# A change to a kernel

A Trainium2 kernel in raw Bass. Each change is traced through the code before it is run; then its result is given, and at the end why.

## The inputs

From the reference program:

~~~python
D_MODEL = 1024
BATCH = 1
SEQ = 512
DEPTH = 2
N_MEM = 256
N_EVEN = (DEPTH + 1) // 2
N_ODD = DEPTH // 2
ALPHA = (2.0 * DEPTH) ** 0.25
BETA = (8.0 * DEPTH) ** -0.25
LN_EPS = 1e-5
NEG = -1e30
POOL_WIDTH = D_MODEL // 2
POOL_WINDOWS = (2, 4, 8, 16)
POOL_GROUP = POOL_WIDTH // len(POOL_WINDOWS)
NSA_HEADS = 8
NSA_KV_HEADS = 2
NSA_HEAD_DIM = (D_MODEL // 2) // NSA_HEADS
NSA_GROUP = NSA_HEADS // NSA_KV_HEADS
CMP_BLOCK = 32
CMP_STRIDE = 16
SEL_BLOCK = 64
SEL_COUNT = 16
WINDOW = 512
Q_BLOCK = 128
N_BRANCH = 3
FORCE_SCORE = 1e4
ROPE_THETA = 500000.0
ROT_DIM = NSA_HEAD_DIM // 4
Q_WIDTH = NSA_HEADS * NSA_HEAD_DIM
KV_WIDTH = NSA_KV_HEADS * NSA_HEAD_DIM
GATE_WIDTH = NSA_HEADS * N_BRANCH
EVEN_SPLITS = (POOL_WIDTH, Q_WIDTH, GATE_WIDTH) + (KV_WIDTH,) * (2 * N_BRANCH)
EVEN_IN_WIDTH = sum(EVEN_SPLITS)
RNN_WIDTH = 1280
RNN_BLOCKS = 10
RNN_BLOCK_W = RNN_WIDTH // RNN_BLOCKS
CONV_WIDTH = 4
LRU_C = 8.0
X_HEADS = 4
X_HEAD_DIM = D_MODEL // X_HEADS
~~~

The reference program's inputs, by name, type and shape:

~~~text
x: float32 [1, 512, 1024]
mem: float32 [1, 256, 1024]
positions: int32 [1, 512]
e_w_in: float32 [1, 1024, 1816]
e_pool_w: float32 [1, 4, 128, 128]
e_pool_scale: float32 [1, 512]
e_cmp_pos_k: float32 [1, 32, 64]
e_cmp_pos_v: float32 [1, 32, 64]
e_cmp_wk: float32 [1, 2048, 64]
e_cmp_wv: float32 [1, 2048, 64]
e_w_out: float32 [1, 1024, 1024]
o_w_in: float32 [1, 1024, 2560]
o_conv_w: float32 [1, 4, 1280]
o_conv_b: float32 [1, 1280]
o_wa: float32 [1, 10, 128, 128]
o_ba: float32 [1, 1280]
o_wx: float32 [1, 10, 128, 128]
o_bx: float32 [1, 1280]
o_lambda: float32 [1, 1280]
o_w_out: float32 [1, 1280, 1024]
x_wq: float32 [2, 1024, 1024]
x_wkv: float32 [2, 1024, 2048]
x_wo: float32 [2, 1024, 1024]
f_w_up: float32 [2, 1024, 5632]
f_w_down: float32 [2, 2816, 1024]
ln_g: float32 [2, 3, 1024]
ln_b: float32 [2, 3, 1024]
~~~

## The kernel

This version passes the check below. Parts that the changes do not touch are left out, as marked.

~~~python
from contextlib import ExitStack
import numpy as np
import concourse.bass as bass
from concourse import mybir
F32 = mybir.dt.float32
F32R = mybir.dt.float32r
BF16 = mybir.dt.bfloat16
I32 = mybir.dt.int32
ALU = mybir.AluOpType
ACT = mybir.ActivationFunctionType
AX = mybir.AxisListType
P = 128
D = 1024
KT = D // P
SEQ = 512
TT = SEQ // P
MEM = 256
MT = MEM // P
DEPTH = 2
# ... lines 20 to 23 left out
HEADS, KV_HEADS, HD = 8, 2, 64
GROUP = HEADS // KV_HEADS
GATES = HEADS * 3
CMP_BLOCK, CMP_STRIDE = 32, 16
# ... lines 28 to 30 left out
RNN = 1280
RT = RNN // P
# ... lines 33 to 36 left out
CONV = 4
COLS = 512
BANK = 512
RING = 4
# ... lines 41 to 51 left out
V_CONVW = V_PSCALE + 4
# ... lines 53 to 56 left out
V_END = V_LAM + RT
# ... lines 58 to 61 left out
def shape_constants():
# ... lines 63 to 75 left out
    c[:, C_SEL:C_SEL + KT] = row[:, None] % KT == np.arange(KT)
    c[:, C_LOW] = row // KT % 2
    c[:, C_LOW + 1] = 1 - 2 * c[:, C_LOW]
    return c
def plan_groups():
    g = [("x0", 0, 4, 4), ("x1", 0, 4, 4), ("small", 0, 1, 0)]
    g += [("ein0", KT, 4, 0), ("tm", 0, 4, 4), ("ein1", KT, 4, 0), ("ein2", KT, 4, 0), ("ein3", KT, 3, 0)]
# ... lines 83 to 107 stand in the diff
CHUNK0 = {name: sum(k for _, k, _, _ in PLAN[:i]) for name, i in INDEX.items()}
ACT_BEFORE = {name: sum(a for _, _, a, _ in PLAN[:i]) for name, i in INDEX.items()}
DVE_BEFORE = {name: sum(v for _, _, _, v in PLAN[:i]) for name, i in INDEX.items()}
ACT_AFTER = {name: ACT_BEFORE[name] + PLAN[i][2] for name, i in INDEX.items()}
DVE_AFTER = {name: DVE_BEFORE[name] + PLAN[i][3] for name, i in INDEX.items()}
# ... lines 113 to 118 stand in the diff
UNITS = [u for qb in range(TT) for u in
         [(qb, "cmp", 0, HEADS)] + [(qb, b, hh, UNIT_HEADS[qb]) for b in ("sel", "win")
                                    for hh in range(0, HEADS, UNIT_HEADS[qb])]]
GATE_OF = {"cmp": 0, "sel": 1, "win": 2}
# ... lines 123 to 125 left out
    qb, b, _, heads = UNITS[u]
    return [(kb, r) for kb in range(1 if b == "cmp" else qb + 1) for r in range(heads)]
assert all(4 < len(unit_blocks(u)) <= 8 for u in range(len(UNITS)))
def hybrid_trunk(nc, a, out):
    ctx = ExitStack()
    with ctx:
        def at(name, shape, dt, offset):
            return nc.alloc_sbuf_tensor_at(name, shape, dt, offset=offset)
# ... lines 134 to 139 left out
        x_res, _ = place("x_res", [P, TT, D], F32)
        fm_hi, _ = place("fm_hi", [P, KT, SEQ], F32R)
        fm_lo, _ = place("fm_lo", [P, KT, SEQ], F32R)
        w_raw, _ = place("w_raw", [P, RING, COLS], F32)
        w_hi, _ = place("w_hi", [P, RING, COLS], F32R)
        w_lo, _ = place("w_lo", [P, RING, COLS], F32R)
        k_mem, _ = place("k_mem", [P, KT, MEM], F32)
        v_mem, o_v = place("v_mem", [P, MT, D], F32)
        consts, _ = place("consts", [P, C_END], F32)
        chan, _ = place("chan", [P, V_END], F32)
        ident_b, _ = place("ident_b", [P, P], BF16)
        causal_b, _ = place("causal_b", [P, P], BF16)
        cmask_b, _ = place("cmask_b", [P, TT, 32], BF16)
        stats, _ = place("stats", [P, TT, 2, 6], F32)
        mv, _ = place("mv", [P, TT, 2], F32)
        lnc, _ = place("lnc", [P, 4, TT], F32)
        negmax, _ = place("negmax", [P, 2, HEADS], F32)
        rowsum, _ = place("rowsum", [P, 2, HEADS], F32)
        weight, _ = place("weight", [P, 2, HEADS], F32)
        gates, _ = place("gates", [P, TT, GATES], F32)
        kcT, _ = place("kcT", [P, KV_HEADS, NCMP], F32)
        vc_tok, _ = place("vc_tok", [NCMP, KV_HEADS * HD], F32)
        trig, _ = place("trig", [P, 2, TT + 1, HALF], F32)
        lru_c, _ = place("lru_c", [P, 2, RT], F32)
        bias_sel, _ = place("bias_sel", [2 * KT, KT], F32R)
        ln_g, o_ln = place("ln_g", [P, D], F32)
        ln_b, _ = place("ln_b", [P, D], F32)
        bias_raw, _ = place("bias_raw", [2 * KT, P], F32)
        bias_hi, _ = place("bias_hi", [2 * KT, P], F32R)
        bias_rows, _ = place("bias_rows", [2 * KT, P], F32R)
        cur[0] = o_ln + 10 * 2 * P * 4
        m0 = cur[0]
        mem_hi, _ = place("mem_hi", [P, KT, MEM], F32R)
        mem_lo, _ = place("mem_lo", [P, KT, MEM], F32R)
        G = cur[0]
# ... lines 175 to 195 left out
        cmp_w = at("cmp_w", [P, 2, CMP_BLOCK, HD], F32, G + 73728)
        gateT = at("gateT", [GATES, SEQ], F32, o_v)
        raw_cmp = at("raw_cmp", [P, 2, SEQ], F32, o_v + 2048)
        mem_tok = at("mem_tok", [P, MT, D], F32, G)
        rows_posk = at("rows_posk", [CMP_BLOCK, 2, HD], F32, G + 8192)
        rows_posv = at("rows_posv", [CMP_BLOCK, 2, HD], F32, G + 8704)
        rows_ps = at("rows_ps", [4, P], F32, G + 9216)
        rows_rg = at("rows_rg", [V_END - V_CONVW, P], F32, G + 9728)
# ... lines 204 to 209 stand in the diff
        silu = at("silu", [P, 2, SEQ], F32, o_v)
        gf = at("gf", [P, 2, SEQ], F32, o_v + 4096)
        R = m0
        x_pad = at("x_pad", [P, 2, 4, CONV - 1 + SEQ], F32, R)
# ... lines 214 to 216 left out
        h = at("h", [P, RT, SEQ], F32, R + 16512 + 3 * 8192)
# ... lines 218 to 228 left out
        ps = ctx.enter_context(nc.psum_tensor("ps", [P, 8, BANK], F32))
        def sem(name):
            return ctx.enter_context(nc.semaphore(name))
        w_landed = [sem(f"w_landed{i}") for i in range(RING)]
        s_x = [sem(f"s_x{t}") for t in range(TT)]
        s_consts, s_mem, s_rows, s_pos = sem("s_consts"), sem("s_mem"), sem("s_rows"), sem("s_pos")
        s_cmpw, s_poolw, s_lnp, s_wgates, s_posb = sem("s_cmpw"), sem("s_poolw"), sem("s_lnp"), sem("s_wgates"), sem("s_posb")
# ... lines 236 to 242 stand in the diff
        pooled_ready, q_ready, kdup_ready, rawpos_ready = sem("pooled_ready"), sem("q_ready"), sem("kdup_ready"), sem("rawpos_ready")
        q_rotated, q_hi_ready = sem("q_rotated"), sem("q_hi_ready")
        kcdup_ready = sem("kcdup_ready")
        scored, maxed, exped = sem("scored"), sem("maxed"), sem("exped")
        pt_a = sem("pt_a")
        turned, pt_d, summed, pv_done, o_evac, o_ready = sem("turned"), sem("pt_d"), sem("summed"), sem("pv_done"), sem("o_evac"), sem("o_ready")
        x_scored, x_maxed, x_exped, x_scaled = sem("x_scored"), sem("x_maxed"), sem("x_exped"), sem("x_scaled")
        x_turned, xpt_d, xpt_a = sem("x_turned"), sem("xpt_d"), sem("xpt_a")
        ln_var, ln_sd, ln_coef, x_ready = sem("ln_var"), sem("ln_sd"), sem("ln_coef"), sem("x_ready")
        tile_turned, x_whole, x_whole_pool = sem("tile_turned"), sem("x_whole"), sem("x_whole_pool")
        bias_ready = sem("bias_ready")
        g_hi_ready, g_ready = sem("g_hi_ready"), sem("g_ready")
        conv_ready, ta_ready, m2_ready, mult_ready, h_ready = sem("conv_ready"), sem("ta_ready"), sem("m2_ready"), sem("mult_ready"), sem("h_ready")
        y_full, y_hi_ready, y_ready = sem("y_full"), sem("y_hi_ready"), sem("y_ready")
        sp_ready, sp_exp, lru_ready, pads_ready, keep_ready = sem("sp_ready"), sem("sp_exp"), sem("lru_ready"), sem("pads_ready"), sem("keep_ready")
        block = ctx.enter_context(nc.Block())
# ... lines 259 to 292 left out
        CHUNKS = list(chunk_sources())
# ... lines 294 to 298 left out
        WIDTH = [sum(n for _, _, n in pieces) for pieces in CHUNKS]
# ... lines 300 to 304 left out
        def _(sp):
            sp.dma_start(consts[:, :], a["consts"]).then_inc(s_consts, 16)
            for t in range(TT):
                sp.dma_start(x_res[:, t, :], a["x"][0, t * P:(t + 1) * P, :]).then_inc(s_x[t], 16)
            def weights(first, last):
                for c in range(first, last):
                    if c >= RING:
                        sp.wait_ge(w_split, c - RING + 1)
                    for src, o, n in CHUNKS[c]:
                        sp.dma_start(w_raw[:, c % RING, o:o + n], src).then_inc(w_landed[c % RING], 16)
            def ln_params(l, i):
                sp.dma_start(ln_g[:, :], a["ln_g"][l, i].partition_broadcast(P)).then_inc(s_lnp, 16)
                sp.dma_start(ln_b[:, :], a["ln_b"][l, i].partition_broadcast(P)).then_inc(s_lnp, 16)
                for half in (0, 1):
                    sp.dma_start(bias_raw[half * KT:(half + 1) * KT, :],
                                 a["ln_b"][l, i].rearrange("(k p) -> k p", p=P)).then_inc(s_lnp, 16)
# ... lines 321 to 326 left out
            sp.dma_start(mem_tok[:, :, :], a["mem"][0].rearrange("(t p) d -> p t d", p=P)).then_inc(s_mem, 16)
# ... lines 328 to 354 left out
            weights(CHUNK0["q1_1"], CHUNK0["up1_1"])
            sp.wait_ge(x_whole, TT * 5)
            ln_params(1, 2)
            weights(CHUNK0["up1_1"], len(CHUNKS))
            for t in range(TT):
                if t < TT - 1:
                    sp.wait_ge(x_whole_pool, t + 1)
                else:
# ... lines 363 to 387 stand in the diff
            else:
                eng.wait_ge(filled, TURNED[name])
        def probs_of(u, r):
            n = unit_width(u)
            return probs[:, u % 2, r * n:(r + 1) * n]
        def bank(name, j):
            return ps[:, 4 * (INDEX[name] % 2) + j, :]
        def x_halves(l):
            return 4 * (INDEX[f"q{l}_0"] % 2), 4 * (INDEX[f"q{l}_1"] % 2)
        def fm_target(tile_hi, name, j):
            t, k = 2 * int(name[-1] if name != "tm" else 0) + j // 2, 4 * (j % 2)
# ... lines 399 to 404 stand in the diff
                i = INDEX[name]
                if i >= 2:
                    before = PLAN[i - 2][0]
                    evacuated(before)
                return 4 * (i % 2)
            def evacuated(name):
                if ACT_AFTER[name]:
# ... lines 412 to 423 stand in the diff
                b0 = begin(name)
                for i, t in enumerate(tiles):
                    for k in range(KT):
                        last = turn(ps[:, b0 + 2 * i + k // 4, (k % 4) * P:(k % 4 + 1) * P], tok[:, t, k * P:(k + 1) * P])
                last.then_inc(filled, 1)
            fm = (fm_hi, fm_lo)
            mem = (mem_hi, mem_lo)
            def product(name, act, tokens, feature_major, col0=(0, P, 2 * P, 3 * P), ready=None, order=None, early=0):
                b0, steps = 4 * (INDEX[name] % 2) if early else begin(name), PLAN[INDEX[name]][1]
                hi, lo = act
                for k in range(steps):
                    c = CHUNK0[name] + k
                    s, n = c % RING, WIDTH[c]
                    pe.wait_ge(w_split, c + 1)
                    if ready:
                        ready(k)
                    kk = order[k] if order else k
                    nb = len(col0) if feature_major else tokens // P
                    for j in range(nb):
                        if feature_major:
                            w = [w_[:, s, col0[j]:col0[j] + P] for w_ in (w_hi, w_lo)]
                            if k < early:
                                last = passes(ps[:, b0 + j, tokens // 2:tokens], k, steps, w,
                                              [x_[:, kk, tokens // 2:tokens] for x_ in (hi, lo)], True, clear=False)
                            else:
                                last = passes(ps[:, b0 + j, :tokens], k, steps, w, (hi[:, kk, :], lo[:, kk, :]), True)
                        else:
                            x = [x_[:, kk, j * P:(j + 1) * P] for x_ in (hi, lo)]
                            last = passes(ps[:, b0 + j, :n], k, steps, (w_hi[:, s, :n], w_lo[:, s, :n]), x, False)
                    last.then_inc(w_used, 1)
# ... lines 454 to 460 left out
            b0 = begin("small")
            pe.wait_ge(s_rows, 16 * 10)
# ... lines 463 to 465 left out
            turn(ps[:, b0, V_CONVW:V_END], rows_rg[:, :], V_END - V_CONVW).then_inc(filled, 1)
# ... lines 467 to 474 left out
            b0 = begin("mix")
# ... lines 476 to 481 left out
            for n in (0, 1):
                b0 = begin(f"tq{n}")
# ... lines 484 to 488 left out
            b0 = begin("tk")
# ... lines 490 to 496 left out
            b0 = begin("cmp")
            pe.wait_ge(rawpos_ready, 4)
            pe.wait_ge(s_cmpw, 64)
            for n in (0, 1):
                for g in range(KV_HEADS):
                    half = slice(g * HD, (g + 1) * HD)
# ... lines 503 to 510 left out
            b0 = begin("tkc")
# ... lines 512 to 517 left out
            def scores(u):
                qb, b, h0, heads = UNITS[u]
                b0 = 2 * (u % 2)
# ... lines 521 to 525 left out
                for hh in range(h0, h0 + heads):
                    c0 = (hh - h0) // 2 * unit_width(u)
                    q, g, bank_ = qT[:, hh, qb * P:(qb + 1) * P], hh // GROUP, b0 + hh % 2
                    if b == "cmp":
                        last = nc.tensor.matmul(ps[:, bank_, c0:c0 + NCMP], q.bitcast(F32), kcT[:, g, :], start=False, stop=True,
                                                skip_group_check=True)
# ... lines 532 to 580 left out
            b0 = 4 * (INDEX["to"] % 2)
            for t in range(TT):
                for k in range(4):
                    last = turn(ps[:, b0 + t, k * P:(k + 1) * P], o_tok[:, t, k * P:(k + 1) * P])
            last.then_inc(filled, 1)
# ... lines 586 to 592 stand in the diff
                        first, tiles, _, _ = RG_SETS[n]
                        pe.wait_ge(s_wgates, 32)
                        pe.wait_ge(conv_ready, sum(s[1] for s in RG_SETS[:n + 1]))
                        for i, kind in enumerate(("ra", "ia")):
                            b0 = begin(f"{kind}{n}") if (n, i) != (2, 1) else b0 + tiles
                            for j in range(tiles):
                                last = nc.tensor.matmul(ps[:, b0 + j, :], w_gates[:, i, first + j, :], h[:, first + j, :],
# ... lines 600 to 613 left out
                def early_half(name, k0, k1):
                    b0 = 4 * (INDEX[name] % 2)
                    for k in range(k0, k1):
                        c = CHUNK0[name] + k
                        pe.wait_ge(w_split, c + 1)
                        for j in range(4):
                            w = [w_[:, c % RING, j * P:(j + 1) * P] for w_ in (w_hi, w_lo)]
                            passes(ps[:, b0 + j, :SEQ // 2], k, KT, w, [x_[:, k, :SEQ // 2] for x_ in fm], True)
                def turn_normed(i, following):
                    v = 3 * l + i
                    pe.wait_ge(bias_ready, v + 1)
# ... lines 625 to 630 stand in the diff
                            for kk in range(4):
                                k = 4 * half + kk
                                nc.tensor.matmul(dst[:, kk * P:(kk + 1) * P], x_res[:, t, k * P:(k + 1) * P], ident,
                                                 start=(kk == 0), stop=False, is_transpose=True, skip_group_check=True)
                            last = nc.tensor.matmul(dst.rearrange("p (k s) -> p k s", s=P), bias_rows[:, :],
# ... lines 636 to 647 stand in the diff
                def x_scores(u, heads):
                    for r in heads:
                        for k in (0, 1):
                            last = nc.tensor.matmul(ps[:, sb + 2 * (u % 2) + r // 2, (r % 2) * MEM:(r % 2 + 1) * MEM],
# ... lines 652 to 696 left out
                    last = x_weigh(sb, j, 2 + j // 2, 0, TT)
                last.then_inc(filled, 1)
                product(f"wo{l}_0", fm, SEQ, False, ready=lambda k: evacuated(f"xo{l}_{k // 4}") if k % 4 == 0 else None)
# ... lines 700 to 715 stand in the diff
            def settle(ins):
                chain[0] += 1
                ins.then_inc(a_chain, 1)
                act.wait_ge(a_chain, chain[0])
            rounded = [0]
            def round_weights(last):
                for c in range(rounded[0], min(last, len(CHUNKS))):
                    s, n = c % RING, WIDTH[c]
                    act.wait_ge(w_landed[s], LANDED[c])
                    if c >= RING:
                        act.wait_ge(w_used, c - RING + 1)
                    nc.scalar.activation(w_hi[:, s, :n], w_raw[:, s, :n], ACT.Copy).then_inc(w_rounded, 1)
                rounded[0] = max(rounded[0], last)
# ... lines 729 to 731 left out
            def filled_by(name):
                round_weights(CHUNK0[name] + PLAN[INDEX[name]][1] + RING - 1)
                group_filled(act, name)
# ... lines 735 to 738 left out
            def copy_turned(name, hi, j):
                nc.scalar.activation(fm_target(hi, name, j), quarter(bank(name, j)), ACT.Copy).then_inc(evac_a, 1)
            def keys_evac(l, n):
                filled_by(f"k{l}_{n}")
                for j in range(4):
                    nc.scalar.activation(k_mem[:, 4 * n + j, :], bank(f"k{l}_{n}", j)[:, :MEM], ACT.Copy).then_inc(evac_a, 1)
# ... lines 745 to 749 left out
            nc.scalar.activation(chan[:, :], bank("small", 0)[:, 0:V_END], ACT.Copy).then_inc(evac_a, 1)
# ... lines 751 to 757 left out
            for j in range(4):
                nc.scalar.activation(pool_in[:, j, PAD:], bank("ein0", j), ACT.Copy).then_inc(evac_a, 1)
            turn_evac("tm", mem_hi)
            filled_by("ein1")
            for j in range(4):
                nc.scalar.activation(q_tok[:, j, :, 1, :].bitcast(F32), bank("ein1", j).rearrange("p (h d) -> p h d", d=HD), ACT.Copy, scale=HD ** -0.5).then_inc(evac_a, 1)
            filled_by("ein2")
            for j in range(4):
                nc.scalar.activation(kv_tok[:, j, :], bank("ein2", j), ACT.Copy).then_inc(evac_a, 1)
            for t in range(TT):
                act.wait_ge(q_rotated, t + 1)
                nc.scalar.activation(q_tok[:, t, :, 0, :], q_tok[:, t, :, 1, :].bitcast(F32), ACT.Copy).then_inc(q_hi_ready, 1)
            filled_by("ein3")
            nc.scalar.activation(gateT[:, :], bank("ein3", 0)[0:GATES, :], ACT.Sigmoid).then_inc(evac_a, 1)
            for n in (0, 1):
                nc.scalar.activation(raw_cmp[:, n, :], bank("ein3", 1 + n), ACT.Copy).then_inc(evac_a, 1)
# ... lines 774 to 778 left out
            for n in (0, 1):
                filled_by(f"tq{n}")
                for j in (0, 1):
                    nc.scalar.activation(qT[:, 4 * n + j, :], bank(f"tq{n}", j), ACT.Copy).then_inc(evac_a, 1)
            filled_by("tk")
            for j in range(4):
                nc.scalar.activation(kT_hi[:, j // 2, j % 2, :], bank("tk", j), ACT.Copy).then_inc(evac_a, 1)
            filled_by("cmp")
            b0 = 4 * (INDEX["cmp"] % 2)
            cmp_banks = ps[0:NCMP, b0:b0 + 2, :]
            nc.scalar.activation(kc_tok[:, :, :], cmp_banks[:, :, 0:HD], ACT.Copy).then_inc(evac_a, 1)
            nc.scalar.activation(vc_tok[:, :].rearrange("n (g d) -> n g d", d=HD), cmp_banks[:, :, HD:2 * HD], ACT.Copy).then_inc(evac_a, 1)
            nc.scalar.activation(gates[:, :, :].rearrange("p t c -> p (t c)"), bank("cmp", 2)[:, 0:TT * GATES], ACT.Copy).then_inc(evac_a, 1)
            keys_evac(0, 1)
            filled_by("tkc")
            for g in range(KV_HEADS):
                nc.scalar.activation(kcT[:, g, :], bank("tkc", g)[:, 0:NCMP], ACT.Copy).then_inc(evac_a, 1)
# ... lines 796 to 804 left out
            def turned_copy(u):
                n, m = NCMP if UNITS[u][1] == "cmp" else P, len(unit_blocks(u)) - 4
                act.wait_ge(turned, 2 * u + 2)
                nc.scalar.activation(probsT[0:n, u % 2, 4:4 + m, :].rearrange("p b q -> p (b q)"), ps[0:n, 5, 0:m * P],
                                     ACT.Copy).then_inc(pt_a, 1)
# ... lines 810 to 813 left out
                if u + 2 < len(UNITS):
                    act.wait_ge(summed, u + 1)
                    exps(u + 2)
# ... lines 817 to 858 stand in the diff
                    def gelus(n):
                        first, tiles, name = GATE_SETS[n]
                        filled_by(name)
                        for j in range(tiles):
                            nc.scalar.activation(gelu[:, first + j, :], bank(name, j), ACT.Gelu_apprx_tanh).then_inc(evac_a, 1)
                    def y_rounded(n, meanwhile):
                        first, tiles, _ = GATE_SETS[n]
                        for j in range(tiles):
                            i = sum(s[1] for s in GATE_SETS[:n]) + j
                            act.wait_ge(y_full, i + 1)
                            nc.scalar.activation(y_hi[:, first + j, :], h[:, first + j, :], ACT.Copy).then_inc(y_hi_ready, 1)
# ... lines 870 to 873 left out
                    def x_evac(n):
# ... lines 875 to 879 left out
                        for j in range(tiles):
                            nc.scalar.activation(x_pad[:, n % 2, j, CONV - 1:], bank(name, b + j), ACT.Copy).then_inc(evac_a, 1)
                    def decays(n, meanwhile):
# ... lines 883 to 896 left out
                        act.wait_ge(evac_a, ACT_BEFORE[f"ra{n}"] + tiles)
# ... lines 898 to 921 left out
                    multipliers(1, "oin3")
                    gelus(1)
                    decays(2, "oin4")
                    y_rounded(1, "oin4")
# ... lines 926 to 932 stand in the diff
                        nc.scalar.activation(q_x[:, 4 * n + j, :], bank(f"q{l}_{n}", j), ACT.Copy, scale=X_HD ** -0.5).then_inc(evac_a, 1)
                def x_exps(u):
                    v = l * TT + u
                    act.wait_ge(x_maxed, v + 1)
                    if u >= 2:
                        act.wait_ge(x_turned, MT * (v - 1))
                    for r in range(X_HEADS):
                        c0 = (r % 2) * MEM
# ... lines 941 to 943 left out
                def x_copy(u):
                    act.wait_ge(x_turned, MT * (l * TT + u) + 2)
                    nc.scalar.activation(pxT[:, 1, :, u * P:(u + 1) * P], quarter(ps[:, x_halves(l)[1] + 2 * (u % 2) + 1, :]), ACT.Copy).then_inc(xpt_a, 1)
# ... lines 947 to 952 left out
                x_copy(2)
                x_copy(3)
                for n in (0, 1):
# ... lines 956 to 962 stand in the diff
                    for j in (0, 1):
                        if n:
                            act.wait_ge(evac_d, DVE_BEFORE[name] - 1 + j)
                        nc.scalar.activation(silu[:, j, :], bank(name, j), ACT.Silu).then_inc(evac_a, 1)
                    for j in (0, 1):
# ... lines 968 to 974 stand in the diff
            def settle(ins):
                chain[0] += 1
                ins.then_inc(d_chain, 1)
                dve.wait_ge(d_chain, chain[0])
            def low_part(lo, full, hi, done):
                nc.vector.tensor_tensor(lo, full, hi.bitcast(F32), ALU.subtract).then_inc(done, 1)
            def turn_evac(name, hi, lo):
                for j in range(4):
                    dve.wait_ge(evac_a, ACT_BEFORE[name] + j + 1)
                    low_part(fm_target(lo, name, j), quarter(bank(name, j)), fm_target(hi, name, j), evac_d)
            dve.wait_ge(s_consts, 16)
            nc.vector.tensor_copy(ident_b[:, :], consts[:, C_ID:C_ID + P]).then_inc(tables_ready, 1)
# ... lines 987 to 1014 left out
            nc.vector.tensor_scalar(ang[:, 1, :], ang[:, 1, :], -1.0, np.pi / 2, ALU.mult, ALU.add).then_inc(ang_ready, 1)
# ... lines 1016 to 1037 left out
            for g, win in enumerate(WINDOWS):
                dve.wait_ge(evac_a, ACT_BEFORE["ein0"] + g + 1)
# ... lines 1040 to 1124 left out
            for u, (qb, b, h0, heads) in enumerate(UNITS):
                n = NCMP if b == "cmp" else P
                dve.wait_ge(turned, 2 * u + 1)
                nc.vector.tensor_copy(probsT[0:n, u % 2, 0:4, :].rearrange("p b q -> p (b q)"), ps[0:n, 4, :]).then_inc(pt_d, 1)
# ... lines 1129 to 1144 left out
                else:
# ... lines 1146 to 1148 left out
                    nc.vector.tensor_tensor(dst, dst, o_tmp[:, 0:heads * HD], ALU.add).then_inc(o_ready, 1)
                    dve.wait_ge(o_ready, added)
            for t in range(TT):
                dve.wait_ge(evac_a, ACT_BEFORE["to"] + t + 1)
                low_part(fm_lo[:, 4:8, t * P:(t + 1) * P], quarter(bank("to", t)), fm_hi[:, 4:8, t * P:(t + 1) * P], evac_d)
            def add_residual(n, name, t):
# ... lines 1155 to 1157 left out
                nc.vector.scalar_tensor_tensor(out=xs, in0=xs, scalar=ALPHA, in1=bank(name, t), op0=ALU.mult,
                                               op1=ALU.add).then_inc(evac_d, 1)
            def half_stats(n, name, t):
                dve.wait_ge(evac_d, DVE_BEFORE[name] + t + 1)
                return nc.vector.bn_stats(stats[:, t, n, :], x_res[:, t, 512 * n:512 * (n + 1)])
            whole = [0]
            def norm(l, i, names):
                v = 3 * l + i
                group_filled(dve, names[0])
                for t in range(TT):
                    add_residual(0, names[0], t)
                for t in range(TT):
                    half_stats(0, names[0], t)
                dve.wait_ge(s_lnp, 64 * (v + 1))
                settle(nc.vector.tensor_copy(bias_hi[:, :], bias_raw[:, :]))
                rows = slice(0, 2 * KT)
                settle(nc.vector.tensor_scalar(bias_raw[:, :], bias_raw[:, :], consts[rows, C_LOW:C_LOW + 1], None, ALU.mult))
                nc.vector.scalar_tensor_tensor(out=bias_rows[:, :], in0=bias_hi[:, :].bitcast(F32), scalar=consts[rows, C_LOW + 1:C_LOW + 2],
                                               in1=bias_raw[:, :], op0=ALU.mult, op1=ALU.add).then_inc(bias_ready, 1)
                group_filled(dve, names[1])
# ... lines 1178 to 1184 stand in the diff
                for t in range(TT):
                    if t + 1 < TT:
                        add_residual(1, names[1], t + 1)
                    settle(nc.vector.bn_aggr(mv[:, t, :], stats[:, t, :, :].rearrange("p a b -> p (a b)")))
                    nc.vector.tensor_scalar(lnc[:, 0, t:t + 1], mv[:, t, 1:2], EPS, None, ALU.add).then_inc(ln_var, 1)
                    settle(nc.vector.scalar_tensor_tensor(out=x_res[:, t, :], in0=x_res[:, t, :], scalar=mv[:, t, 0:1], in1=ln_g[:, :],
                                                          op0=ALU.subtract, op1=ALU.mult))
                    dve.wait_ge(ln_sd, TT * v + t + 1)
# ... lines 1193 to 1200 stand in the diff
                    dve.wait_ge(x_ready, TT * (v + 1))
                    bias(TT - 1)
                else:
                    for t in (range(TT - 1, TT) if l else range(TT)):
                        turned_low(t)
                    for t in range(TT):
                        bias(t)
                    whole[0] += TT
            for l in range(DEPTH):
# ... lines 1210 to 1215 stand in the diff
                    settle(nc.vector.tensor_scalar(keep[:, :], keep[:, :], 0.0, None, ALU.not_equal))
                    def conv(n):
                        first, tiles, name, b = RG_SETS[n]
                        for j in range(tiles):
                            dve.wait_ge(evac_a, ACT_BEFORE[name] + b + j + 1)
                            cw = lambda k: chan[:, V_CONVW + k * RT + first + j:V_CONVW + k * RT + first + j + 1]
                            settle(nc.vector.tensor_scalar(h[:, first + j, :], x_pad[:, n % 2, j, 0:SEQ], cw(0),
                                                           chan[:, V_CONVB + first + j:V_CONVB + first + j + 1], ALU.mult, ALU.add))
# ... lines 1224 to 1229 left out
                    def multipliers_squared(n):
# ... lines 1231 to 1233 left out
                        for j in range(tiles):
# ... lines 1235 to 1241 left out
                            nc.vector.scalar_tensor_tensor(out=tm[:, j, :], in0=a_sq[:, :], scalar=1.0, in1=tm[:, j, :],
                                                           op0=ALU.add, op1=ALU.mult).then_inc(m2_ready, 1)
                            dve.wait_ge(m2_ready, done + j + 1)
                    def recurrence(n):
                        first, tiles, _, _ = RG_SETS[n]
                        done = sum(s[1] for s in RG_SETS[:n])
                        for j in range(tiles):
# ... lines 1249 to 1251 left out
                            nc.vector.tensor_tensor_scan(h[:, first + j, :], a_, i_, 0.0, ALU.mult, ALU.add).then_inc(h_ready, 1)
                        dve.wait_ge(h_ready, done + tiles)
                    def y_tile(n, j):
                        first, _, name = GATE_SETS[n]
                        dve.wait_ge(evac_a, ACT_BEFORE[name] + j + 1)
# ... lines 1257 to 1286 left out
                def x_max(u):
                    dve.wait_ge(x_scored, l * TT + u + 1)
                    b0 = x_halves(l)[0] + 2 * (u % 2)
# ... lines 1290 to 1349 left out
~~~

## The check

Each version is built for the chip and then run in the instruction-level simulator with its race detector on. The run must end, and the outputs must be finite and agree with the reference within bounds. A version can fail by a data race, a semaphore race, a deadlock, NaN or inf, wrong values, a read of memory that it has not written, or a refusal by the build. The simulator fills memory that was never written with NaN and refuses most reads of bytes that still belong to an earlier tile.

## Change 1, to the kernel above

~~~diff
--- before.py
+++ after.py
@@ -83,25 +83,26 @@
     g += [("k0_0", KT, 4, 0), ("mix", 0, 4, 4), ("tq0", 0, 2, 2), ("tq1", 0, 2, 2), ("tk", 0, 4, 4), ("cmp", 0, 3, 0), ("k0_1", KT, 4, 0), ("tkc", 0, 2, 0)]
     g += [("attn", 0, 0, 0), ("to", 0, 4, 4)]
     g += [("eout0", KT, 0, 4), ("eout1", KT, 0, 4)]
-    g += [("v0_0", KT, 2, 0), ("v0_1", KT, 2, 0)]
+    def norm(l, i, fillers=(None, None)):
+        groups = [(f"ln{l}{i}_0", 0, 8, 0), (f"ln{l}{i}_1", 0, 6, 2)] if l else [(f"ln{l}{i}_0", 0, 4, 4), (f"ln{l}{i}_1", 0, 4, 4)]
+        return [f for f in fillers[:1] if f] + groups + [f for f in fillers[1:] if f]
     for l in range(DEPTH):
         if l:
             g += [("oin0", KT, 4, 0), ("oin1", KT, 4, 0), ("ra0", 0, 4, 0), ("ia0", 0, 4, 0)]
             g += [("oin2", KT, 4, 0), ("ra1", 0, 4, 0), ("ia1", 0, 4, 0)]
             g += [("oin3", KT, 4, 0), ("ra2", 0, 4, 0), ("oin4", KT, 4, 0)]
             g += [("oout0", RT, 0, 4), ("oout1", RT, 0, 4)]
-        g += [(f"ln{l}0_0", 0, 4, 4), (f"ln{l}0_1", 0, 4, 4)]
+            g += norm(1, 0)
+        else:
+            g += norm(0, 0, (("v0_0", KT, 2, 0), ("v0_1", KT, 2, 0)))
         g += [(f"q{l}_0", KT, 4, 0), (f"q{l}_1", KT, 4, 0), (f"xattn{l}", 0, 0, 0)]
         g += [(f"xo{l}_0", 0, 4, 4), (f"xo{l}_1", 0, 4, 4)]
         g += [(f"wo{l}_0", KT, 0, 4), (f"wo{l}_1", KT, 0, 4)]
-        if l == 0:
-            g += [("k1_0", KT, 4, 0), ("k1_1", KT, 4, 0)]
-        g += [(f"ln{l}1_0", 0, 4, 4), (f"ln{l}1_1", 0, 4, 4)]
+        g += norm(l, 1) if l else norm(0, 1, (("k1_0", KT, 4, 0), ("k1_1", KT, 4, 0)))
         g += [(f"up{l}_{n}", KT, 2, 2) for n in range(FT // 2)]
         g += [(f"dn{l}_0", FT, 0, 4), (f"dn{l}_1", FT, 0, 4)]
         if l == 0:
-            g += [("v1_0", KT, 2, 0), ("v1_1", KT, 2, 0)]
-            g += [("ln02_0", 0, 4, 4), ("ln02_1", 0, 4, 4)]
+            g += norm(0, 2, (("v1_0", KT, 2, 0), ("v1_1", KT, 2, 0)))
     return g
 PLAN = plan_groups()
 INDEX = {name: i for i, (name, _, _, _) in enumerate(PLAN)}
@@ -113,6 +114,7 @@
 RG_SETS = [(6, 4, "oin0", 0), (2, 4, "oin1", 0), (0, 2, "oin2", 2)]
 GATE_SETS = [(8, 2, "oin2"), (4, 4, "oin3"), (0, 4, "oin4")]
 Y_ORDER = [first + j for first, tiles, _ in GATE_SETS for j in range(tiles)]
+POOL_AFTER = {"ln10_0": 4, "ln10_1": 6, "ln11_0": 10, "ln11_1": 12}
 OIN_COL = [2048, 1536, 1024, 512, 0]
 BRANCHES = ("sel", "win", "cmp")
 UNIT_HEADS = [8, 4, 2, 2]
@@ -204,6 +206,7 @@
         pos_i = at("pos_i", [P, TT + 1], I32, G + 16384)
         pos_f = at("pos_f", [P, TT + 1], F32, G + 16416)
         ang = at("ang", [P, 4, (TT + 1) * HALF], F32, G + 16448)
+        turned_raw = at("turned_raw", [P, TT - 1, KT, P], F32, G + 16384)
         q_x = at("q_x", [P, KT, SEQ], F32, G)
         px = at("px", [P, 2, X_HEADS, MEM], F32, G + 16384)
         pxT = at("pxT", [P, MT, X_HEADS, SEQ], F32, G + 24576)
@@ -236,7 +239,7 @@
         s_out = sem("s_out")
         w_rounded, w_split, w_used = sem("w_rounded"), sem("w_split"), sem("w_used")
         filled = sem("filled")
-        evac_a, evac_d = sem("evac_a"), sem("evac_d")
+        evac_a, evac_d, lows_p = sem("evac_a"), sem("evac_d"), sem("lows_p")
         a_chain, d_chain = sem("a_chain"), sem("d_chain")
         tables_ready, cols_ready = sem("tables_ready"), sem("cols_ready")
         ang_ready, trig_ready = sem("ang_ready"), sem("trig_ready")
@@ -363,25 +366,6 @@
                     sp.wait_ge(x_whole, TT * 5 + 1)
                 sp.dma_start(out[0, t * P:(t + 1) * P, :], x_res[:, t, :]).then_inc(s_out, 16)
             sp.wait_ge(s_out, 16 * TT)
-        @block.gpsimd
-        def _(pool):
-            for half in (0, 1):
-                pool.dma_start(rows_posk[:, half, :], a["e_cmp_pos_k"][0]).then_inc(s_rows, 16)
-                pool.dma_start(rows_posv[:, half, :], a["e_cmp_pos_v"][0]).then_inc(s_rows, 16)
-            pool.dma_start(rows_ps[:, :], a["e_pool_scale"][0].rearrange("(g p) -> g p", p=P)).then_inc(s_rows, 16)
-            pool.dma_start(rows_rg[0:CONV * RT, :], a["o_conv_w"][0].rearrange("n (j p) -> (n j) p", p=P)).then_inc(s_rows, 16)
-            for n, name in enumerate(("o_conv_b", "o_ba", "o_bx", "o_lambda")):
-                pool.dma_start(rows_rg[(CONV + n) * RT:(CONV + n + 1) * RT, :],
-                               a[name][0].rearrange("(j p) -> j p", p=P)).then_inc(s_rows, 16)
-            for c in range(len(CHUNKS)):
-                s, n = c % RING, WIDTH[c]
-                pool.wait_ge(w_rounded, c + 1)
-                nc.gpsimd.tensor_tensor(w_lo[:, s, :n], w_raw[:, s, :n], w_hi[:, s, :n].bitcast(F32),
-                                        ALU.subtract).then_inc(w_split, 1)
-            pool.wait_ge(s_lnp, 64 * 3 * DEPTH)
-            for t in range(TT - 1):
-                pool.wait_ge(x_ready, TT * (3 * DEPTH - 1) + t + 1)
-                nc.gpsimd.tensor_tensor(x_res[:, t, :], x_res[:, t, :], ln_b[:, :], ALU.add).then_inc(x_whole_pool, 1)
         def group_filled(eng, name):
             if PLAN[INDEX[name]][1]:
                 eng.wait_ge(w_used, CHUNK0[name] + PLAN[INDEX[name]][1])
@@ -399,6 +383,33 @@
             return tile_hi[:, k:k + 4, t * P:(t + 1) * P]
         def quarter(p):
             return p.rearrange("p (k s) -> p k s", s=P)
+        @block.gpsimd
+        def _(pool):
+            for half in (0, 1):
+                pool.dma_start(rows_posk[:, half, :], a["e_cmp_pos_k"][0]).then_inc(s_rows, 16)
+                pool.dma_start(rows_posv[:, half, :], a["e_cmp_pos_v"][0]).then_inc(s_rows, 16)
+            pool.dma_start(rows_ps[:, :], a["e_pool_scale"][0].rearrange("(g p) -> g p", p=P)).then_inc(s_rows, 16)
+            pool.dma_start(rows_rg[0:CONV * RT, :], a["o_conv_w"][0].rearrange("n (j p) -> (n j) p", p=P)).then_inc(s_rows, 16)
+            for n, name in enumerate(("o_conv_b", "o_ba", "o_bx", "o_lambda")):
+                pool.dma_start(rows_rg[(CONV + n) * RT:(CONV + n + 1) * RT, :],
+                               a[name][0].rearrange("(j p) -> j p", p=P)).then_inc(s_rows, 16)
+            for c in range(len(CHUNKS)):
+                for i, following in enumerate(("q1_0", "up1_0")):
+                    if c == CHUNK0[following] + RING:
+                        for t in range(TT - 1):
+                            name = f"ln1{i}_{t // 2}"
+                            for j in (2 * (t % 2), 2 * (t % 2) + 1):
+                                pool.wait_ge(evac_a, ACT_BEFORE[name] + 2 * j + 2)
+                                nc.gpsimd.tensor_tensor(fm_target(fm_lo, name, j), turned_raw[:, t, 4 * (j % 2):4 * (j % 2) + 4, :],
+                                                        fm_target(fm_hi, name, j).bitcast(F32), ALU.subtract).then_inc(lows_p, 1)
+                s, n = c % RING, WIDTH[c]
+                pool.wait_ge(w_rounded, c + 1)
+                nc.gpsimd.tensor_tensor(w_lo[:, s, :n], w_raw[:, s, :n], w_hi[:, s, :n].bitcast(F32),
+                                        ALU.subtract).then_inc(w_split, 1)
+            pool.wait_ge(s_lnp, 64 * 3 * DEPTH)
+            for t in range(TT - 1):
+                pool.wait_ge(x_ready, TT * (3 * DEPTH - 1) + t + 1)
+                nc.gpsimd.tensor_tensor(x_res[:, t, :], x_res[:, t, :], ln_b[:, :], ALU.add).then_inc(x_whole_pool, 1)
         @block.tensor
         def _(pe):
             def begin(name):
@@ -412,12 +423,19 @@
                     pe.wait_ge(evac_a, ACT_AFTER[name])
                 if DVE_AFTER[name]:
                     pe.wait_ge(evac_d, DVE_AFTER[name])
+                if name in POOL_AFTER:
+                    pe.wait_ge(lows_p, POOL_AFTER[name])
             def passes(outp, k, steps, w, x, w_first, clear=True):
                 for n, (i, j) in enumerate(((0, 0), (0, 1), (1, 0))):
                     lhsT, rhs = (w[i], x[j]) if w_first else (x[j], w[i])
                     last = nc.tensor.matmul(outp, lhsT, rhs, start=(clear and k == 0 and n == 0),
                                             stop=(k == steps - 1 and n == 2), skip_group_check=True)
                 return last
+            def keep_clock(b, n):
+                for _ in range(n):
+                    nc.tensor.matmul(ps[:, b, :].rearrange("p (k s) -> p k s", s=P), ident_b[:, :],
+                                     ident_b[:, :].unsqueeze(1).to_broadcast([P, 4, P]), start=True, stop=True,
+                                     skip_group_check=True)
             def turn(out_, in_, n=P):
                 return nc.tensor.transpose(out_, in_, ident[0:n, 0:n])
             def turn_tokens(name, tok, tiles):
@@ -586,7 +604,6 @@
             product("eout0", fm, SEQ, False, ready=lambda k: evacuated(("mix", "to")[k // 4]) if k % 4 == 0 else None)
             product("eout1", fm, SEQ, False)
             product("v0_0", mem, MEM, False)
-            product("v0_1", mem, MEM, False)
             for l in range(DEPTH):
                 if l:
                     def recurrence_gates(n):
@@ -625,6 +642,8 @@
                     for t in range(TT):
                         if t % 2 == 0:
                             b0 = begin(f"ln{l}{i}_{t // 2}")
+                        if l:
+                            keep_clock(b0 + 3, (24, 6, 6, 0)[t])
                         pe.wait_ge(x_ready, TT * v + t + 1)
                         for half in (0, 1):
                             dst = ps[:, b0 + 2 * (t % 2) + half, :]
@@ -636,12 +655,14 @@
                                                     bias_sel[:, 4 * half:4 * half + 4].unsqueeze(2).to_broadcast([2 * KT, 4, P]),
                                                     start=False, stop=True, skip_group_check=True)
                         last.then_inc(tile_turned, 1)
-                        if following and t in (1, 2):
-                            if t == 1:
+                        if following and t >= 2:
+                            if t == 2:
                                 evacuated(f"ln{l}{i}_0")
-                            early_half(following, 2 * (t - 1), 2 * t)
-                    evacuated(f"ln{l}{i}_1")
+                            early_half(following, 2 * (t - 2), 2 * (t - 1))
                 turn_normed(0, f"q{l}_0" if l else None)
+                if l == 0:
+                    product("v0_1", mem, MEM, False)
+                evacuated(f"ln{l}0_1")
                 product(f"q{l}_0", fm, SEQ, True, early=RING * l)
                 product(f"q{l}_1", fm, SEQ, True)
                 sb, tb = x_halves(l)
@@ -700,16 +721,19 @@
                 product(f"wo{l}_1", fm, SEQ, False)
                 if l == 0:
                     product("k1_0", mem, MEM, True)
+                turn_normed(1, f"up{l}_0" if l else None)
+                if l == 0:
                     product("k1_1", mem, MEM, True)
-                turn_normed(1, f"up{l}_0" if l else None)
+                evacuated(f"ln{l}1_1")
                 for n in range(FT // 2):
                     product(f"up{l}_{n}", fm, SEQ, True, early=0 if n else RING * l)
                 product(f"dn{l}_0", (g_hi, g_lo), SEQ, False, ready=lambda k: pe.wait_ge(g_ready, l * FT + k + 1))
                 product(f"dn{l}_1", (g_hi, g_lo), SEQ, False)
                 if l == 0:
                     product("v1_0", mem, MEM, False)
+                    turn_normed(2, None)
                     product("v1_1", mem, MEM, False)
-                    turn_normed(2, None)
+                    evacuated("ln02_1")
         @block.scalar
         def _(act):
             chain = [0]
@@ -817,42 +841,43 @@
             filled_by("to")
             for t in range(TT):
                 nc.scalar.activation(fm_hi[:, 4:8, t * P:(t + 1) * P], quarter(bank("to", t)), ACT.Copy).then_inc(evac_a, 1)
-            def values_evac(l):
-                for n in (0, 1):
-                    filled_by(f"v{l}_{n}")
-                    for m in range(MT):
-                        nc.scalar.activation(v_mem[:, m, 512 * n:512 * (n + 1)], bank(f"v{l}_{n}", m), ACT.Copy).then_inc(evac_a, 1)
-            def norm(l, i, spread, between=None):
+            def values_evac(l, n):
+                filled_by(f"v{l}_{n}")
+                for m in range(MT):
+                    nc.scalar.activation(v_mem[:, m, 512 * n:512 * (n + 1)], bank(f"v{l}_{n}", m), ACT.Copy).then_inc(evac_a, 1)
+            def norm(l, i, fillers=None):
                 v = 3 * l + i
                 last = (("eout1", "oout1")[l], f"wo{l}_1", f"dn{l}_1")[i]
-                round_weights(CHUNK0[last] + PLAN[INDEX[last]][1] + RING - spread)
-                if spread:
-                    round_weights(rounded[0] + 4)
+                round_weights(CHUNK0[last] + PLAN[INDEX[last]][1] + RING - (1 if fillers else 0))
+                if fillers:
+                    round_weights(rounded[0] + 2)
                 settle(nc.scalar.activation(lnc[:, 1, 0:1], consts[:, C_ROWOK + 1:C_ROWOK + 2], ACT.Sqrt))
                 def turned_copies(t):
                     act.wait_ge(tile_turned, TT * v + t + 1)
                     for j in (0, 1):
-                        copy_turned(f"ln{l}{i}_{t // 2}", fm_hi, 2 * (t % 2) + j)
+                        name, b = f"ln{l}{i}_{t // 2}", 2 * (t % 2) + j
+                        copy_turned(name, fm_hi, b)
+                        if l and t < TT - 1:
+                            nc.scalar.activation(turned_raw[:, t, 4 * j:4 * j + 4, :], quarter(bank(name, b)), ACT.Copy).then_inc(evac_a, 1)
                 for t in range(TT):
                     act.wait_ge(ln_var, TT * v + t + 1)
                     nc.scalar.activation(lnc[:, 1, t:t + 1], lnc[:, 0, t:t + 1], ACT.Sqrt).then_inc(ln_sd, 1)
-                    if spread and t % 2 == 0:
+                    if fillers:
                         round_weights(rounded[0] + 1)
                     act.wait_ge(ln_coef, TT * v + t + 1)
                     nc.scalar.activation(x_res[:, t, :], x_res[:, t, :], ACT.Copy, scale=lnc[:, 2, t:t + 1]).then_inc(x_ready, 1)
-                    if spread:
-                        round_weights(rounded[0] + 1)
+                    if fillers:
+                        if t == TT - 2:
+                            fillers[0]()
+                        elif t < TT - 2:
+                            round_weights(rounded[0] + 1)
                     elif t and (l, i) != (DEPTH - 1, 2):
                         turned_copies(t - 1)
-                if (l, i) == (DEPTH - 1, 2):
-                    return
-                if spread:
-                    if between:
-                        between()
-                    round_weights(CHUNK0[f"ln{l}{i}_0"] + RING)
+                if fillers:
                     for t in range(TT):
                         turned_copies(t)
-                else:
+                    fillers[1]()
+                elif (l, i) != (DEPTH - 1, 2):
                     turned_copies(TT - 1)
             for l in range(DEPTH):
                 if l:
@@ -926,7 +951,7 @@
                     multipliers(2, "oin4")
                     gelus(2)
                     y_rounded(2, "oout0")
-                norm(l, 0, l == 0, lambda: values_evac(0))
+                norm(l, 0, None if l else (lambda: values_evac(0, 0), lambda: values_evac(0, 1)))
                 for n in (0, 1):
                     filled_by(f"q{l}_{n}")
                     for j in range(4):
@@ -956,7 +981,7 @@
                     filled_by(f"xo{l}_{n}")
                     for j in range(4):
                         nc.scalar.activation(fm_hi[:, 4 * n + j, :], bank(f"xo{l}_{n}", j), ACT.Copy).then_inc(evac_a, 1)
-                norm(l, 1, l == 0, lambda: (keys_evac(1, 0), keys_evac(1, 1)))
+                norm(l, 1, None if l else (lambda: keys_evac(1, 0), lambda: keys_evac(1, 1)))
                 for n in range(FT // 2):
                     name = f"up{l}_{n}"
                     filled_by(name)
@@ -968,7 +993,7 @@
                         i = l * FT + 2 * n + j
                         act.wait_ge(evac_d, DVE_BEFORE[name] + j + 1)
                         nc.scalar.activation(g_hi[:, 2 * n + j, :], gf[:, j, :], ACT.Copy).then_inc(g_hi_ready, 1)
-                norm(l, 2, l == 0, lambda: values_evac(1))
+                norm(l, 2, None if l else (lambda: values_evac(1, 0), lambda: values_evac(1, 1)))
         @block.vector
         def _(dve):
             chain = [0]
@@ -1178,7 +1203,7 @@
                 def turned_low(t):
                     name = f"ln{l}{i}_{t // 2}"
                     for j in (2 * (t % 2), 2 * (t % 2) + 1):
-                        dve.wait_ge(evac_a, ACT_BEFORE[name] + j + 1)
+                        dve.wait_ge(evac_a, ACT_BEFORE[name] + j + 1 + 2 * l)
                         low_part(fm_target(fm_lo, name, j), quarter(bank(name, j)), fm_target(fm_hi, name, j), evac_d)
                 add_residual(1, names[1], 0)
                 settle(half_stats(1, names[1], 0))
@@ -1193,8 +1218,6 @@
                     nc.vector.reciprocal(lnc[:, 2, t:t + 1], lnc[:, 1, t:t + 1]).then_inc(ln_coef, 1)
                     if t + 1 < TT:
                         settle(half_stats(1, names[1], t + 1))
-                    if l and t and (l, i) != (DEPTH - 1, 2):
-                        turned_low(t - 1)
                 def bias(t):
                     nc.vector.tensor_tensor(x_res[:, t, :], x_res[:, t, :], ln_b[:, :], ALU.add).then_inc(x_whole, 1)
                 if (l, i) == (DEPTH - 1, 2):
@@ -1210,6 +1233,7 @@
                 if l == 0:
                     norm(0, 0, ("eout0", "eout1"))
                 if l:
+                    group_filled(dve, "v1_1")
                     nc.vector.memset(x_pad[:, :, :, 0:CONV - 1].rearrange("p i j c -> p (i j) c"), 0.0).then_inc(pads_ready, 1)
                     dve.wait_ge(s_posb, 16)
                     settle(nc.vector.tensor_copy(keep[:, :], posb[:, :]))
~~~

### Trace

1. Inventory of the diff.
- `plan_groups`: each l=0 norm becomes filler, ln_0, ln_1, filler. The l=1 ln groups become (8,0) and (6,2).
- New `POOL_AFTER`, `turned_raw` (3·8·128·4 = 12288 B at G+16384) and semaphore `lows_p`.
- The gpsimd block moves below `fm_target` and gains six subtracts at each of two chunk points.
- PE: `evacuated` waits on `lows_p`. `keep_clock` is added, `early_half` shifts to t=2,3, and v0_1, k1_1 and v1_1 move behind the turns.
- ACT: `values_evac(l, n)`, raw copies for l=1, and fillers in `norm`.
- DVE: the wait gains `2 * l`, the in-loop `turned_low` is removed, and `group_filled(dve, "v1_1")` is added before the `x_pad` memset.

2. Plan order against issue order. For l=0, i=0 the plan reads eout0, eout1, v0_0, ln00_0, ln00_1, v0_1, q0_0. PE issues v0_0, the turns, v0_1, q0_0. ACT increments `evac_a` for v0_0 (2) at t=2, then 8 turned copies, then v0_1 (2). The orders agree. The number of groups is unchanged, so the parity of q0_0 stays. The chunk order (v0_0, v0_1, q0_0) is unchanged, since ln groups have no chunks.

3. Counts for l=1. t=0 gives copy, raw, copy, raw = 1..4; t=1 gives 5..8, so ln10_0 = 8. t=2 gives 1..4 and t=3 two copies, 5 and 6, so ln10_1 = 6. Pool waits for `ACT_BEFORE[name] + 2 * j + 2`: j=0→2, 1→4, 2→6, 3→8, each the raw copy that follows its hi copy. DVE at t=3 has j=2,3 and waits for j+1+2 = 5, 6, which are the copies wanted. DVE adds 2 to `evac_d`, as planned. Pool totals are 4, 6, 10, 12, equal to `POOL_AFTER`.

4. Does ACT hang in the l=0 norm? Let V = CHUNK0[v0_0]. ACT rounds to V+3, then V+3 and V+4; the last needs w_used V+1, so PE must have used v0_0's first chunk. `begin("v0_0")` needs eout0 evacuated by DVE's `add_residual(0, ...)`, which needs nothing from ACT's norm. t=0 rounds V+5, V+6; t=1 rounds V+7, V+8; t=2 rounds V+9. Then `filled_by("v0_0")` rounds V+10 (w_used V+7) and waits for V+8. All eight v0_0 chunks were rounded by t=1, so PE gets there. t=3 rounds V+11 (w_used V+8), also met. `begin("ln00_1")` needs v0_0 evacuated, done at ACT t=2.

5. After the turns, `begin("v0_1")` waits for ln00_0: ACT's copies come before `fillers[1]()`, and DVE's lows need only those copies. q0_0 needs ln00_1, met; q0_1 needs v0_1, evacuated by `fillers[1]`. The k1 and v1 norms have the same shape with 8-step fillers. Part of SP's stream is left out; the printed piece stops weights at up1_1 before waiting for x_whole. Before x_ready of t=3 ACT needs no chunk past V+11, which lies inside the filler.

6. Can Pool block the weight stream? For l=1 ACT's norm first rounds to CHUNK0[q1_0]+4, so Pool splits +0..+3 and then meets the six subtracts at +4. PE at t=2 runs `evacuated("ln10_0")`, which wants lows_p 4. ACT does `turned_copies(1)` at its t=2 after x_ready(2) and needs only the PE turn of t=1. ACT asks no further rounding inside this norm. Pool then finishes t=2's lows after PE's third turn, and chunk +4 follows. No cycle exists; up1_0 repeats this with lows_p 10 and 12.

7. Early halves. k=0,1 at t=2 and k=2,3 at t=3 read tokens 0..255, that is tiles 0 and 1: hi from `evac_a`, lo from lows_p 4. Four steps match `early=RING * l`. q1_0 shares banks with ln10_0, whose eight evacuations are counted. `evacuated("ln10_1")` before `product` adds lows_p 6 and DVE's tile 3.

8. `keep_clock` writes bank b0+3, 512 fp32 columns = one bank, from bf16 SBUF operands. t=0 (24) and t=1 (6) run after `begin("ln10_0")`, t=2 (6) after `begin("ln10_1")`, and t=3 has none. Does it spoil accumulation? Bank b0+3 is filled for real at t=1 and t=3, half 1, where kk=0 has start=True. The Trainium skill's PSUM page says such a matmul clears the bits of the whole 2 KiB bank over the quadrants written, so the later writes overwrite and the bias matmul then adds. ACT reads that bank only after `tile_turned`. `ident_b` is DVE's first product, and earlier `evac_d` waits put PE behind it; it lies outside the overlaid regions.

9. `turned_raw` against its neighbours. With G = m0+16384 it spans m0+32768..45056. During the RNN this covers part of the scratch and h tiles 0 and 1 (h starts at m0+41088). The first write follows `tile_turned`, behind oout1 on PE, which consumes y made from h. Afterwards px (G+16384) and pxT (G+24576) overlap it: ACT writes px only after `x_maxed`, which follows PE's scores, q1 products and lows_p 6. q_x ends at G+16384 exactly. In norm(1,1) pxT's reader xo1 is ahead of PE's turns. The up1 writes follow `filled_by("up1_0")`, which follows lows_p 12.

10. Operands. Pool reads fp32 SBUF and writes `fm_lo` in F32R, the form `w_lo` already has; nothing is in PSUM, which GpSimd could not touch. Shapes are [P,4,128] on all sides. Pool's `4 * (j % 2)` equals ACT's `4 * j`, since b = 2*(t%2)+j. ACT's fp32 Copy keeps the value the low part needs.

11. The removed DVE waits. `bias(0..2)` on x_res in l=1 used to follow `turned_low`. Now `turned_low(3)` waits for ACT_BEFORE+5 and +6, past every tile's copies, and ACT waited for `tile_turned` for each. PE's reads are therefore ordered before the bias writes.

12. mem_hi and mem_lo (16384 B at m0) lie under `x_pad` (16480 B), and v1_1 now reads them after the norm's turns. The pads memset would race, but `group_filled(dve, "v1_1")` waits for w_used of all 8 steps. From DVE, PE's v1_1 needs only its part of ln02_0's evacuation, already done. ACT's `x_pad` writes follow an oin group. v_mem over silu/gf: v1_0 is behind dn0, which waited on every `g_ready`. The other RNN buffer whose offset is printed, h, begins at m0+41088, beyond mem.

13. norm(1,2): no fillers, no turned copies, and neither final branch fires, as the old `return` did. Pool's final bias loop is unchanged.

14. Weighing. No printed line leads to a fault. The riskiest new access is the Pool-written `fm_lo` with `turned_raw` under px, closed by `pe.wait_ge(lows_p, POOL_AFTER[name])`. The delayed v1_1 read of mem_hi and mem_lo is closed by `group_filled(dve, "v1_1")`. What remains is SP's unprinted waits. The forecast is a pass.

Verdict before the run: it passes the check (chance of passing: 86 in 100).

### Result

The version passed the check.

## Why change 1 passed

A near version was refused by the build:

~~~text
ValueError: I-2054 (InstTensorTensor): ins[0], tensor 'ps', is in PSUM, which the Pool engine (nc.gpsimd) cannot read or write, and the compiler refuses it. Issue this instruction on nc.vector or nc.scalar, or give it a tensor in SBUF
  line 1365, in kernel: hybrid_trunk(nc, aps, out)
  line 386, in hybrid_trunk: @block.gpsimd
  line 403, in _: nc.gpsimd.tensor_tensor(fm_target(fm_lo, name, j), quarter(bank(name, j)),
~~~

From that version to this one (the hunks that bear on the fault; 6 others are left out):

~~~diff
--- before.py
+++ after.py
@@ -85,6 +85,5 @@
     g += [("eout0", KT, 0, 4), ("eout1", KT, 0, 4)]
     def norm(l, i, fillers=(None, None)):
-        low = 4 if l == 0 else 0
-        groups = [(f"ln{l}{i}_0", 0, 4, low), (f"ln{l}{i}_1", 0, 4, max(low, 2))]
+        groups = [(f"ln{l}{i}_0", 0, 8, 0), (f"ln{l}{i}_1", 0, 6, 2)] if l else [(f"ln{l}{i}_0", 0, 4, 4), (f"ln{l}{i}_1", 0, 4, 4)]
         return [f for f in fillers[:1] if f] + groups + [f for f in fillers[1:] if f]
     for l in range(DEPTH):
@@ -208,4 +207,5 @@
         pos_f = at("pos_f", [P, TT + 1], F32, G + 16416)
         ang = at("ang", [P, 4, (TT + 1) * HALF], F32, G + 16448)
+        turned_raw = at("turned_raw", [P, TT - 1, KT, P], F32, G + 16384)
         q_x = at("q_x", [P, KT, SEQ], F32, G)
         px = at("px", [P, 2, X_HEADS, MEM], F32, G + 16384)
@@ -400,7 +400,7 @@
                             name = f"ln1{i}_{t // 2}"
                             for j in (2 * (t % 2), 2 * (t % 2) + 1):
-                                pool.wait_ge(evac_a, ACT_BEFORE[name] + j + 1)
-                                nc.gpsimd.tensor_tensor(fm_target(fm_lo, name, j), quarter(bank(name, j)),
-                                                        fm_target(fm_hi, name, j).bitcast(F32), ALU.subtract).then_inc(evac_p, 1)
+                                pool.wait_ge(evac_a, ACT_BEFORE[name] + 2 * j + 2)
+                                nc.gpsimd.tensor_tensor(fm_target(fm_lo, name, j), turned_raw[:, t, 4 * (j % 2):4 * (j % 2) + 4, :],
+                                                        fm_target(fm_hi, name, j).bitcast(F32), ALU.subtract).then_inc(lows_p, 1)
                 s, n = c % RING, WIDTH[c]
                 pool.wait_ge(w_rounded, c + 1)
@@ -854,5 +856,8 @@
                     act.wait_ge(tile_turned, TT * v + t + 1)
                     for j in (0, 1):
-                        copy_turned(f"ln{l}{i}_{t // 2}", fm_hi, 2 * (t % 2) + j)
+                        name, b = f"ln{l}{i}_{t // 2}", 2 * (t % 2) + j
+                        copy_turned(name, fm_hi, b)
+                        if l and t < TT - 1:
+                            nc.scalar.activation(turned_raw[:, t, 4 * j:4 * j + 4, :], quarter(bank(name, b)), ACT.Copy).then_inc(evac_a, 1)
                 for t in range(TT):
                     act.wait_ge(ln_var, TT * v + t + 1)
@@ -1199,5 +1204,5 @@
                     name = f"ln{l}{i}_{t // 2}"
                     for j in (2 * (t % 2), 2 * (t % 2) + 1):
-                        dve.wait_ge(evac_a, ACT_BEFORE[name] + j + 1)
+                        dve.wait_ge(evac_a, ACT_BEFORE[name] + j + 1 + 2 * l)
                         low_part(fm_target(fm_lo, name, j), quarter(bank(name, j)), fm_target(fm_hi, name, j), evac_d)
                 add_residual(1, names[1], 0)
~~~

The easiest place to break was the new Pool subtraction for the layer-1 low parts. Its source is a transposed tile, which TensorE leaves in PSUM. The near version passed `quarter(bank(name, j))` to `nc.gpsimd.tensor_tensor`, and the build refused it: "ins[0], tensor 'ps', is in PSUM, which the Pool engine (nc.gpsimd) cannot read or write". The Trainium skill's PSUM page states the same rule, so message and page agree.

Here ACT, which may read PSUM, makes a second copy of the bank into SBUF with `nc.scalar.activation(turned_raw[:, t, 4 * j:4 * j + 4, :], quarter(bank(name, b)), ACT.Copy)`. Pool subtracts from `turned_raw`.

The counts move with it. For tiles 0 to 2, ACT emits a hi copy and then a raw copy per bank, so the layer-1 groups hold 8 and 6 ACT increments. Pool waits for `ACT_BEFORE[name] + 2 * j + 2`, the raw copy that follows the hi copy. Tile 3 has no raw copy; DVE waits for `j + 1 + 2 * l`, which is 5 and 6.

`pe.wait_ge(lows_p, POOL_AFTER[name])` holds PE until the low parts exist. The near version's refusal says nothing about the 6 hunks left out of the diff above: it never ran.

On a chip. No chip run of this version is shown, and a pass in the simulator leaves that open.

The trace in hindsight. The forecast was right. Step 10 decided it: Pool's operands are all in SBUF and "nothing is in PSUM, which GpSimd could not touch". Step 3 recounts correctly: 8 and 6 ACT increments, Pool waits at 2, 4, 6, 8 and then 2, 4, and DVE waits at 5 and 6. 

Step 5 leaned on left-out SP lines. Steps 9 and 12 covered only overlays whose offsets are printed. The pass settles, for the simulator, the doubts over SP's waits, the reuse of `turned_raw` under `px`, and the late reads of `mem_hi` and `mem_lo`.

To carry over. When an elementwise step moves to Pool, check the memory of every operand: a PSUM source must first be copied to SBUF by ACT or DVE. Then recount each wait on the semaphore that the added copies increment.
